# A change to a kernel

A Trainium2 kernel in Tile. Each change is traced through the code before it is run; then its result is given, and at the end why.

## The inputs

From the reference program:

~~~python
D_MODEL = 2048
BATCH = 1
SEQ = 256
DEPTH = 1
NSA_HEADS = 8
NSA_GROUPS = 2
NSA_HPG = NSA_HEADS // NSA_GROUPS
NSA_HD = 128
CMP_LEN = 32
CMP_STRIDE = 16
CMP_HID = 256
SLC_LEN = 64
SLC_TOPK = 16
WINDOW = 512
Q_BLOCK = 128
ML_HEADS = 4
ML_DQK = 128
ML_DV = 256
ML_CHUNK = 64
ML_CONV = 4
D_FF = 5632
FFN_CONV = 3
ALPHA = (2 * DEPTH) ** 0.25
BETA = (8 * DEPTH) ** -0.25
LN_EPS = 1e-5
NEG_INF = -1e30
IN_SIZES = (NSA_HEADS * NSA_HD, 3 * 2 * NSA_GROUPS * NSA_HD, 3 * NSA_HEADS,
            2 * ML_HEADS * ML_DQK, ML_HEADS * ML_DV, 2 * ML_HEADS, ML_HEADS * ML_DV, 2 * D_MODEL)
IN_COLS = (NSA_HEADS * NSA_HD + 3 * 2 * NSA_GROUPS * NSA_HD + 3 * NSA_HEADS
           + 2 * ML_HEADS * ML_DQK + ML_HEADS * ML_DV + 2 * ML_HEADS + ML_HEADS * ML_DV + 2 * D_MODEL)
kernel_name = "nsa_mlstm_convffn_hybrid"
_drawn_inputs = setup_inputs
def setup_inputs(seed: int = 0) -> dict:
    key = jax.random.key(seed)
    ks = jax.random.split(key, 24)
    def nrm(k, shape, scale):
        return jax.random.normal(k, shape, jnp.float32) * scale
    d = D_MODEL
    ml_qk_w = 2 * ML_HEADS * ML_DQK
    f_bias = jnp.linspace(3.0, 6.0, ML_HEADS)[None, :] + nrm(ks[9], (DEPTH, ML_HEADS), 0.1)
    i_bias = nrm(ks[10], (DEPTH, ML_HEADS), 0.1)
    return {
        "x": nrm(ks[0], (BATCH, SEQ, d), 1.0),
        "c": nrm(ks[1], (BATCH, d), 1.0),
        "w_ada": nrm(ks[2], (DEPTH, d, 6 * d), d ** -0.5),
        "b_ada": nrm(ks[3], (DEPTH, 6 * d), 0.01),
        "w_in": nrm(ks[4], (DEPTH, d, IN_COLS), d ** -0.5),
        "cmp_pe": nrm(ks[5], (DEPTH, 2, CMP_LEN, NSA_HD), 0.02),
        "cmp_w1": nrm(ks[6], (DEPTH, 2, CMP_LEN * NSA_HD, CMP_HID), (CMP_LEN * NSA_HD) ** -0.5),
        "cmp_w2": nrm(ks[7], (DEPTH, 2, CMP_HID, NSA_HD), CMP_HID ** -0.5),
        "ml_conv_w": nrm(ks[8], (DEPTH, ML_CONV, ml_qk_w), ML_CONV ** -0.5),
        "ml_conv_b": nrm(ks[11], (DEPTH, ml_qk_w), 0.01),
        "ml_gate_b": jnp.concatenate([i_bias, f_bias], axis=-1),
        "ml_norm_g": 1.0 + nrm(ks[12], (DEPTH, ML_HEADS * ML_DV), 0.02),
        "w_br_nsa": nrm(ks[13], (DEPTH, NSA_HEADS * NSA_HD, d), (NSA_HEADS * NSA_HD) ** -0.5),
        "w_br_ml": nrm(ks[14], (DEPTH, ML_HEADS * ML_DV, d), (ML_HEADS * ML_DV) ** -0.5),
        "w_o": nrm(ks[15], (DEPTH, d, d), BETA * d ** -0.5),
        "w_up": nrm(ks[16], (DEPTH, d, 2 * D_FF), d ** -0.5),
        "ffn_conv_w": nrm(ks[17], (DEPTH, FFN_CONV, D_FF), FFN_CONV ** -0.5),
        "ffn_conv_b": nrm(ks[18], (DEPTH, D_FF), 0.01),
        "w_down": nrm(ks[19], (DEPTH, D_FF, d), BETA * D_FF ** -0.5),
        "ln_g": 1.0 + nrm(ks[20], (DEPTH, 2, d), 0.02),
        "ln_b": nrm(ks[21], (DEPTH, 2, d), 0.01),
    }
def setup_inputs(seed=0):
    import zlib
    import numpy as np
    out = dict(_drawn_inputs(seed))
    spreads = {}
    factors = {'b_ada': 6.782,
     'cmp_pe': 198.59,
     'ml_conv_b': 23.334,
     'ml_norm_g': 92.963,
     'ffn_conv_b': 22.893,
     'ln_b': 3.865}
    for name, (base, spread) in spreads.items():
        noise = np.random.default_rng([zlib.crc32(name.encode()), seed]).standard_normal(out[name].shape)
        drawn = base * np.exp(spread * noise) if base else spread * noise
        out[name] = __import__('jax').numpy.asarray(drawn.astype(out[name].dtype))
    for name, factor in factors.items():
        out[name] = (out[name] * factor).astype(out[name].dtype)
    return out
~~~

## The kernel

This version passes the check below. Parts that the changes do not touch are left out, as marked.

~~~python
from contextlib import ExitStack
import concourse.bass as bass
import concourse.tile as tile
from concourse import mybir
from concourse._compat import with_exitstack
F32 = mybir.dt.float32
F32R = mybir.dt.float32r
AF = mybir.ActivationFunctionType
ALU = mybir.AluOpType
AX = mybir.AxisListType
PSUM = bass.MemoryType.PSUM
P = 128
S = 256
D = 2048
KD = D // P
H, G, HPG, HD = 8, 2, 4, 128
NCMP = 15
CMP_LEN, CMP_STRIDE = 32, 16
MH, MDV = 4, 256
DFF = 5632
KF = DFF // P
# ... lines 22 to 28 left out
GROUPS = (3, 6, 7)
# ... lines 30 to 36 left out
RATES = (1.0, 0.75, 0.55)
# ... lines 38 to 41 left out
OFFB, OFFA, OFFN = (16, 48), 48, 64
# ... lines 43 to 48 left out
AW = 392
A_MO, A_G, A_IF, A_V, A_MV = 0, 1024, 1048, 1056, 1568
# ... lines 51 to 57 left out
def order_b(gi):
    kn = GROUPS[gi]
    held, free = range(2 * HELD), range(2 * HELD, 2 * HELD + 8)
    if gi:
        parts = [(ks, g) for ks in STEPS[gi - 1] for g in ((free, held) if ks[-1] == kn - 1 and gi == 1 else (held, free))]
    else:
        parts = [([k], g) for ks in ((0, 1), (2,)) for g in (free, held) for k in ks]
    return [(b, ks) for ks, g in parts for b in g] + [(b, range(kn)) for b in range(16, NBLK)]
@with_exitstack
def build(ctx: ExitStack, tc: tile.TileContext, d, out, dbg=None):
# ... lines 68 to 74 left out
    psm = ctx.enter_context(tc.tile_pool(name="psm", bufs=4, space=PSUM))
# ... lines 76 to 78 left out
    nc.sync.dma_start(head, d["head"])
    epsc = p0.tile([P, 1], F32, name="epsc")
    nc.vector.memset(epsc, EPS)
    modc = p0.tile([P, 6, KD], F32, name="modc")
    parts = p0.tile([P, 2, KD, 2], F32, name="parts")
    st0 = p0.tile([P, 4, 6], F32, name="st_0", tag="st", bufs=2)
    xt = p0.tile([P, 2, D], F32, name="xt", tag="t16")
    ident = head[:, R_ID:R_ID + P]
    upper = cst[:, C_U:C_U + P]
    ones = cst[:, C_ONE:C_ONE + 1].to_broadcast([P, P])
# ... lines 89 to 94 stand in the diff
        return pool.tile([P, 512], dt, name=name, tag="b")
    def load(src, after=None):
        n = src.shape[-1]
        t = wp.tile([P, 1024], F32, name="w", tag="w", bufs=WB[0])
        ins = nc.sync.dma_start(t[:, :n], src)
# ... lines 100 to 107 left out
    def halves(off):
        return [wp.tile([P, 1024 + OFFN], F32R, name=nm, tag=nm, bufs=b)[:, off:off + 1024]
                for nm, b in (("wh", WB[1]), ("wl", WB[2]))]
    def load_split(src, off=0, t=None, after=None, n0=None):
        n = src.shape[-1]
        if t is None:
            t = load(src)
        wh, wl = halves(off)
        hi = nc.scalar.copy(wh[:, :n], t[:, :n])
        while moved:
            behind(moved.pop(0)(), hi)
        lows.append(nc.vector.tensor_sub(wl[:, :n], t[:, :n], wh[:, :n]))
        if after:
            behind(lows[-1], after)
        while added and n0 not in AHEAD[7]:
            behind(lows[-1], added.pop())
        pairs[n0] = hi, lows[-1]
        while slow:
            behind(slow.pop(), lows[-1])
# ... lines 127 to 129 left out
        if n0 == AHEADMOD and blocks:
            behind(blocks[0], hi)
        if fresh:
            fresh[1] -= 1
            if fresh[1] < 0:
                behind(hi, fresh[0])
                fresh.clear()
        return wh, wl
    def split_into(t, hi, lo):
        nc.scalar.copy(hi, t)
# ... lines 140 to 150 stand in the diff
    def rstd_steps(var, out_ap, n, nm, after=None):
        t = p0.tile([P, 3, 8], F32, name="rs_" + nm, tag="rs", bufs=4)
        v, s, q = t[:, 0, :n], t[:, 1, :n], t[:, 2, :n]
        root = nc.scalar.activation(s, var, AF.Sqrt, bias=epsc)
        if after:
            behind(root, after)
        nc.vector.tensor_scalar(v, var, EPS, -0.5, op0=ALU.add, op1=ALU.mult)
        yield
        nc.vector.reciprocal(s, s)
        yield
        if n == 1:
            nc.vector.scalar_tensor_tensor(q, s, v, s, op0=ALU.mult, op1=ALU.mult)
# ... lines 163 to 166 left out
        nc.vector.scalar_tensor_tensor(out_ap, q, 1.5, s, op0=ALU.add, op1=ALU.mult)
        yield
    def rstd(var, out_ap, n, nm, after=None):
        for _ in rstd_steps(var, out_ap, n, nm, after):
# ... lines 171 to 175 left out
    for m in (1, 4):
        nc.vector.tensor_scalar(bada[:, m, :], bada[:, m, :], 1.0, None, op0=ALU.add)
    crow = p0.tile([P, D], F32, name="crow")
    for i in range(4):
        ps = bank(psm, "ps_c")
        for j in range(4):
            nc.tensor.transpose(ps[:, j * P:(j + 1) * P], cs[:, 4 * i + j:4 * i + j + 1].to_broadcast([P, P]),
# ... lines 183 to 221 left out
    def ada_cols(m, n, k0, k1, then=None):
        one = ring and ring[0] is not None
# ... lines 224 to 254 left out
    class Ticker:
        def __init__(self):
            self.q, self.credit, self.late = [], 0.0, []
        def add(self, g, front=False):
# ... lines 259 to 289 left out
    pg = gst.enter_context(tc.tile_pool(name="pg", bufs=1))
    def big(name, offset=0):
        t = p0.tile([P, 2 * KD * S + OFFN], F32R, name=name, tag="hT")[:, offset:offset + 2 * KD * S]
        return t.rearrange("p (k a b) -> p k a b", k=KD, a=2)
    hT = big("hT")
    nT = pg.tile([P, KD, S], F32, name="nT", tag="u16")
    def ln_stats(src, nm):
        st = p0.tile([P, 4, 6], F32, name="st_" + nm, tag="st", bufs=2)
        for c in range(4):
            nc.vector.bn_stats(st[:, c, :], src[:, c * 512:(c + 1) * 512])
        return ln_aggr(st, nm)
    def nmr(mv):
        nc.vector.tensor_scalar(mv[:, 1:2], mv[:, 0:1], mv[:, 2:3], -1.0, op0=ALU.mult, op1=ALU.mult)
    def ln_start(st, nm):
        mv = p0.tile([P, 3], F32, name="mv_" + nm, tag="mv", bufs=4)
        nc.vector.bn_aggr(mv[:, 0:2], st)
        steps = rstd_steps(mv[:, 1:2], mv[:, 2:3], 1, nm)
        next(steps)
        return mv, steps
    def ln_aggr(st, nm):
        mv, steps = ln_start(st, nm)
# ... lines 311 to 314 left out
    def normalise(t, c):
        v = xt[:, t, c * 512:(c + 1) * 512]
        nc.scalar.activation(v, v, AF.Identity, bias=mvx[t][:, 1:2], scale=mvx[t][:, 2:3])
    psx = {}
    def turn(p, t):
        if p not in psx:
            psx[p] = bank(psa, "ps_nT")
        for i in range(2):
            k = 2 * p + i
            nc.tensor.transpose(psx[p][:, (2 * i + t) * P:(2 * i + t + 1) * P],
                                xt[:, t, k * P:(k + 1) * P], ident)
    def turned(p):
        if p == 0:
            return nc.scalar.copy(nT[:, 1, :], psx.pop(p)[:, S:])
        return nc.scalar.copy(nT[:, 2 * p:2 * p + 2, :], psx.pop(p).rearrange("p (a b) -> p a b", a=2))
    psb = {}
    def idle(n, w, z):
        ps = bank(psm, "ps_i")
        for i in range(n):
            tc.keep_in_program_order(nc.tensor.matmul(ps, w, z, start=True, stop=True))
    def modulate_in(k0, k1):
        tmp = t2([P, 2, S], "hm")[:, :k1 - k0, :]
        for k in range(k0, k1):
            blocks.append(nc.scalar.activation(tmp[:, k - k0, :], nT[:, k, :], AF.Identity,
                                               bias=modc[:, 0, k:k + 1], scale=modc[:, 1, k:k + 1]))
        fresh[:] = [nc.scalar.copy(hT[:, k0:k1, 0, :], tmp), 3 if k0 == FIRST2 else 2]
        xlows.append(lambda: nc.vector.tensor_sub(hT[:, k0:k1, 1, :], tmp, hT[:, k0:k1, 0, :]))
    def modulate_one(k, src):
        tmp = t2([P, S], "hm1")
        for o in (hT[:, k, 0, :], tmp):
            nc.scalar.activation(o, src, AF.Identity, bias=modc[:, 0, k:k + 1], scale=modc[:, 1, k:k + 1])
        return lambda: nc.vector.tensor_sub(hT[:, k, 1, :], tmp, hT[:, k, 0, :])
    ready = [FIRST]
    def ada_mod(k0, k1):
        while k0 < k1:
            k = min(k0 + 2, k1)
            yield from ada_cols(0, 2, k0, k, lambda k0=k0, k=k: (modulate_in(k0, k), ready.append(k)))
            k0 = k
# ... lines 353 to 355 left out
    pa = ast.enter_context(tc.tile_pool(name="pa", bufs=1))
    accQ = pa.tile([P, H, S], F32, name="accQ")
    accM = pa.tile([P, 8, S], F32, name="accM", tag="m8")
    early = [t.rearrange("p a b -> p (a b)") for t in (accQ, accM)]
# ... lines 360 to 363 left out
    def one_mod(k, low=lambda f: f()):
        yield from ada_cols(0, 2, k, k + 1, lambda: (low(modulate_one(k, nT[:, k, :])), ready.append(k + 1)))
    first, second, third = ada_cols(0, 2, 0, 1), one_mod(1, later.append), one_mod(2, later.append)
    splits = [halves(OFFB[i % 2]) for i in range(4)]
    begun = [None] * 5
    for j in range(HELD, HELD + 4):
        psb[j] = bank(psm, "ps_b")
    def high(n):
        nc.scalar.copy(splits[n][0], begun[n])
    def low(n):
        lows.append(nc.vector.tensor_sub(splits[n][1], begun[n], splits[n][0]))
# ... lines 375 to 381 stand in the diff
        for t in range(2):
            for c in (0, 1024):
                nc.sync.dma_start(xt[:, t, c:c + 1024], d["x"][t * P:(t + 1) * P, c:c + 1024])
        todo = [next(first) for _ in range(4)]
# ... lines 386 to 392 left out
        for t in range(2):
            st = p0.tile([P, 4, 6], F32, name="st_x%d" % t, tag="st", bufs=2)
            for c in range(4):
                nc.vector.bn_stats(st[:, c, :], xt[:, t, c * 512:(c + 1) * 512])
# ... lines 397 to 403 left out
            mvx.append(mv)
            steps.append(g)
# ... lines 406 to 473 left out
    accC = pa.tile([P, 4, S], F32, name="accC", tag="c4")
    KT = pa.tile([P, G, 2, 2, P], F32, name="KT")
# ... lines 476 to 479 left out
    def conv():
        for b in range(8):
            cw = lambda j: prm[:, R_CW + 4 * b + j:R_CW + 4 * b + j + 1]
# ... lines 483 to 485 left out
            for j in (2, 1, 0):
                sh = 3 - j
# ... lines 488 to 494 left out
    def compress():
# ... lines 496 to 498 left out
        for kv in range(2):
# ... lines 500 to 509 left out
            for i in range(8):
                t = load(d["cmp_w1"][kv * 8 + i])
                for l in range(4):
                    mm(ps[32 * l:32 * l + 32, :256],
# ... lines 514 to 519 left out
            for ho in range(2):
                mm(ps[:, ho * 32:(ho + 1) * 32], hp[:, ho * P:(ho + 1) * P], sel4, True, True)
            if kv:
                gt = t2([P, 4, 3, 16], "gT1")
                nc.scalar.activation(gt, ps[:, :64].rearrange("p (a n) -> p a n", a=4)[:, :, None, :]
                                     .to_broadcast([P, 4, 3, 16]), AF.Gelu_apprx_tanh)
            else:
                gt = pa.tile([P, 2, 32], F32, name="gT0")
                nc.scalar.activation(gt, ps[:, :64].rearrange("p (a b) -> p a b", a=2), AF.Gelu_apprx_tanh)
            gTs.append(gt)
        ps = bank(psa, "ps_kc")
        for ho in range(2):
            mm(ps[:, :32], w2t[:, 0, ho, :], gTs[0][:, ho, :], ho == 0, ho == 1)
        nc.vector.tensor_copy(kcT[:, :, :16], ps[:, :32].rearrange("p (a b) -> p a b", a=2))
        ps = bank(psa, "ps_vc")
        for g in range(2):
            for ho in range(2):
                mm(ps[:48, g * P:(g + 1) * P],
                   gTs[1][:, 2 * ho + g].rearrange("p a n -> p (a n)"), w2t[:, 1, ho, :],
                   ho == 0, ho == 1)
        src = ps[:48, :2 * P].rearrange("p (a b) -> p a b", a=2)
        nc.scalar.copy(vcm, src)
# ... lines 542 to 553 stand in the diff
    gsig = pa.tile([P, 2, 24], F32, name="gsig")
    gview = gsig.rearrange("p t (h b) -> p t h b", b=3)
    so = projA[:, :, A_MO:A_MO + 1024]
    gb = pa.tile([P, 8], F32, name="gb")
    def load_rest():
        msk = t2([P, P], "msk")
        for ins in (nc.sync.dma_start(gb, d["ml_gate_b"][0:1, :].to_broadcast([P, 8])),
# ... lines 561 to 570 left out
    def gate_steps(Pk, nTr):
        mT, Pc = t2([4, S], "mT"), t2([P, 2, H, 16], "Pc")
        Pf = Pc.rearrange("p t h n -> p (t h) n")
        nc.gpsimd.memset(nTr[0:32].bitcast(F32), 0.0)
        nc.vector.tensor_tensor(gif, projA[:, :, A_IF:A_IF + 8], gb[:, None, :].to_broadcast([P, 2, 8]),
                                op=ALU.add)
        nc.vector.tensor_scalar(mn, gif[:, :, 4:8], 0.0, None, op0=ALU.min)
        nc.vector.scalar_tensor_tensor(lf, gif[:, :, 4:8], -1.0, gif[:, :, 4:8], op0=ALU.mult, op1=ALU.min)
# ... lines 579 to 584 left out
        ps = bank(psa, "ps_sT")
# ... lines 586 to 591 left out
        ps = bank(psa, "ps_F")
# ... lines 593 to 598 left out
        ps = bank(psa, "ps_uT")
# ... lines 600 to 605 left out
        ps = bank(psa, "ps_mc")
# ... lines 607 to 610 left out
        for a, b, n in ((0, 0, S), (S, P, P)):
            hi, m = nTr[0:4, a:a + n], mT[:, b:b + n]
# ... lines 613 to 615 left out
        ps = bank(psa, "ps_sc")
# ... lines 617 to 635 left out
    tiles = [0]
    def stream(src, width, per, off=0):
        for i in range(src.shape[0]):
# ... lines 639 to 641 left out
            if n > 4:
                t = load(cut, wide[-1] if ring else None)
                wh, wl = load_split(cut, off[i % 2], t, lows[-1] if n < 7 else None, n)
            else:
                wh, wl = splits[n]
# ... lines 647 to 659 left out
    k0 = 0
    for gi, kn in enumerate(GROUPS):
# ... lines 662 to 665 left out
        rate = None
        comp = []
        def work():
# ... lines 669 to 671 left out
            pace = next(r for n, r in PACE if tiles[0] <= n)
            tk.tick((rate or pace) if nxt or c < 3 else GR2)
# ... lines 674 to 676 left out
        first, lag = {}, []
        def catch_up():
            for args in lag:
                mm(*args)
            lag.clear()
        for b, ks in order_b(gi):
            j = b // 2
            if j not in psb:
                psb[j] = bank(psa if j < HELD else psm, "ps_b")
            ps = psb[j]
            whole = j < HELD
            shared = j < HELD + 4
            for k in ks:
                need(k0 + k)
                wh, wl = next(wb)
                o = ps[:, (b % 2) * S:(b % 2 + 1) * S]
                opening = k == 0 and (not shared or b % 2 == 0 and (not whole or gi == 0))
                new = first.setdefault(k, tiles[0]) == tiles[0]
                if tiles[0] <= 5:
                    continue
                end = k == kn - 1 and (not shared or b % 2 == 1 and not (whole and nxt))
                if not new:
# ... lines 699 to 713 stand in the diff
                    nc.scalar.copy(dst, src)
                else:
                    ins = nc.vector.tensor_add(dst, src, dst)
                    if gi == 1 and b in SLOW:
                        slow.append(ins)
                if not nxt and b == 3:
                    ring.clear()
                    rate = GR1
                    comp.append(compress())
                    tk.add(ada_cols(3, 2, 0, KD))
                if not nxt and b == NBLK - 1:
                    conv()
        for c in range(6):
            pss = [bank(psm, "ps_a%d" % t) for t in range(2)]
            aw = AW if c < 4 else 512
            for k in range(k0, k0 + kn):
                need(k)
                wh, wl = next(wa if c < 4 else wv)
                if k or c:
                    for t in range(2):
                        mm_a(pss[t][:, :aw], hT, k, t, wh, wl, k == k0, k == k0 + kn - 1)
# ... lines 735 to 741 stand in the diff
                dst, src = projA[:, t, c * AW:(c + 1) * AW], pss[t][:, :aw]
                if c >= 4:
                    dst = mv1[:, t, 2 * c - 8:2 * c - 6, :MDV]
                    src = src.rearrange("p (h v) -> p h v", v=MDV)
                if gi == 0:
                    moved.append(lambda dst=dst, src=src: nc.scalar.copy(dst, src))
                else:
                    nc.vector.tensor_add(dst, src, dst)
# ... lines 750 to 754 left out
                    nTr = pa.tile([36, 384], F32R, name="nTr", tag="xe")
                    steps = gate_steps(Pk, nTr)
                    next(steps)
        k0 += kn
    dump("hT", hT.bitcast(F32))
    dump("accC", accC)
    dump("accQ", accQ)
    dump("projA", projA)
    def rows_gen(w, i0, tiles, xT, nm):
        pss = [bank(psm, "ps_%s%d" % (nm, t)) for t in range(2)]
        for i in range(tiles):
            wh, wl = load_split(w[i0 + i])
            for j in range(2):
                k = 2 * i + j
                for t in range(2):
                    mm_a(pss[t], xT, k, t, wh[:, j * 512:(j + 1) * 512], wl[:, j * 512:(j + 1) * 512],
                         k == 0, k == 2 * tiles - 1)
            yield
        yield pss
    def rows(w, i0, tiles, xT, rate, nm):
        for pss in rows_gen(w, i0, tiles, xT, nm):
            if pss is None:
                tk.tick(rate)
        return pss
    gates0 = pg.tile([P, OFFN + 2 * NU0 * 512], F32, name="gates0", tag="gates0")[:, OFFN:]
    gates0 = gates0.rearrange("p (u t n) -> p u t n", u=NU0, t=2)
    held = {}
    def fill_gen():
        for u in range(NU0 + NU1):
            for pss in rows_gen(d["w_mg"], u * 8, 8, hT, "mg"):
                if pss is None:
                    yield
            if u < NU0:
                for t in range(2):
                    nc.scalar.copy(gates0[:, u, t, :], pss[t])
            else:
                held[u] = pss
    filler = fill_gen()
    def fill(n, rate=RATES[0]):
        for _ in range(n):
            if next(filler, 1) is None:
                tk.tick(rate)
    y_nsaT = pg.tile([P, H, 2, S], F32R, name="y_nsaT", tag="u16")
    y_mlT = p0.tile([P, 8, 2, S], F32R, name="y_mlT", tag="t16")
    nev = [0]
    marks = {}
    def evac(dst, src):
        nev[0] += 1
        if nev[0] % NEV:
            return nc.scalar.copy(dst, src)
        nc.vector.tensor_copy(dst, src)
    def nsa_probs(g, t):
        Pt = []
        l8 = pa.tile([P, 4, 2], F32, name="l8", tag="l8", bufs=2)
        nm = pa.tile([P, 4, 2], F32, name="nm", tag="nm", bufs=2)
# ... lines 810 to 861 left out
    def nsa_out(g, t, Pt):
# ... lines 863 to 885 left out
        src = psy.rearrange("p (h k) -> p h k", h=HPG)
        hi = y_nsaT[:, g * HPG:(g + 1) * HPG, 0, t * P:(t + 1) * P]
# ... lines 888 to 892 left out
        ps = bank(psa, "ps_w")
# ... lines 894 to 899 left out
        ps = bank(psa, "ps_S")
# ... lines 901 to 935 left out
    def ml_out(h):
        ps = bank(psa, "ps_yT")
# ... lines 938 to 941 left out
        for c in range(2):
            ng = prm[:, R_NG + 2 * h + c:R_NG + 2 * h + c + 1]
            src, hi = ps[:, c * S:(c + 1) * S], y_mlT[:, 2 * h + c, 0, :]
# ... lines 945 to 998 left out
    def turn_merged(c, tmps):
        for t in range(2):
            ps = bank(psa, "ps_mT")
            for i in range(4):
                nc.tensor.transpose(ps[:, i * P:(i + 1) * P], tmps[t][:, i * P:(i + 1) * P], ident)
            src = ps.rearrange("p (i s) -> p i s", i=4)
            hi, lo = [mgT[:, 4 * c:4 * c + 4, h, t * P:(t + 1) * P] for h in range(2)]
            nc.scalar.copy(hi, src)
            nc.vector.tensor_sub(lo, src, hi)
    def sigmoids(dst, src):
        for t in range(2):
            ins = nc.scalar.activation(dst[t], src[t], AF.Sigmoid)
            if dst[t] is src[t]:
                behind(ins, marks["last"])
        return dst
    def gate_tiles():
        return [pm.tile([P, 512], F32, name="gt", tag="gt", bufs=6) for _ in range(2)]
    for u in held:
        held[u] = sigmoids(gate_tiles(), held[u])
    turn_late = None
    for c in MORD:
        both = []
        for kind, yT in ((1, y_mlT), (0, y_nsaT)):
            u = 2 * c + kind
            if u < NU0:
                gt = [gates0[:, u, t, :] for t in range(2)]
                sigmoids(gt, gt)
            elif u in held:
                gt = held[u]
            else:
                gt = gate_tiles()
                sigmoids(gt, rows(d["w_mg"], u * 8, 8, hT, RATES[1], "mg"))
            pss = rows(d["w_br"], u * 4, 4, yT, RATES[1], "br")
            for t in range(2):
                nc.vector.tensor_mul(gt[t], pss[t], gt[t])
            if turn_late:
                turn_late()
                turn_late = None
            both.append(gt)
        for t in range(2):
            nc.vector.tensor_add(both[0][t], both[0][t], both[1][t])
        turn_late = lambda c=c, tmps=both[0]: turn_merged(c, tmps)
# ... lines 1041 to 1046 left out
    def load_ln(dst, i):
        nc.sync.dma_start(dst[:, 0, :], d["ln_g"][i:i + 1, :].to_broadcast([P, D]))
        nc.sync.dma_start(dst[:, 1, :], d["ln_b"][i:i + 1, :].to_broadcast([P, D]))
    stats = []
    def residual_steps(ps, t, c0, cn, grow, first, st):
        z = xz[:, t, c0:c0 + cn]
        tmp = ps[:, :cn]
        if grow is not None:
            tmp = t2([P, 512], "zt")[:, :cn]
            nc.vector.tensor_mul(tmp, ps[:, :cn], grow[:, c0:c0 + cn])
            yield
        if first:
            nc.vector.scalar_tensor_tensor(z, z, ALPHA, tmp, op0=ALU.mult, op1=ALU.add)
        else:
            nc.vector.tensor_add(z, z, tmp)
        yield
        if st is not None:
            for c in range(c0, c0 + cn, 256):
                stats.append(nc.vector.bn_stats(st[t][:, c // 256, :], xz[:, t, c:c + 256]))
# ... lines 1066 to 1068 left out
    def proj_rows(xT, kn, w, base, grow, first, st, hold, rate, nm, hooks=()):
        n = 0
        hooks = dict(hooks)
        for c in range(3 if hold else 4):
            pss = [bank(psm, "ps_%s%d" % (nm, t)) for t in range(2)]
            for i in range(kn // 2):
                wh, wl = load_split(w[base + n])
                n += 1
                for j in range(2):
                    k = 2 * i + j
                    for t in range(2):
                        mm_a(pss[t], xT, k, t, wh[:, j * 512:(j + 1) * 512],
                             wl[:, j * 512:(j + 1) * 512], k == 0, k == kn - 1)
                tk.tick(rate)
                if n in hooks:
                    hooks[n]()
            for t in range(2):
                residual(pss[t], t, c * 512, 512, grow, first, st)
        if not hold:
            return None
        later, fins = [], []
        for c in range(2):
            c0 = 1536 + 256 * c
            pss = [bank(psm, "ps_%s%d" % (nm, t)) for t in range(2)]
            for k0 in range(0, kn, 4):
                m = min(4, kn - k0)
                keep = hold(c, k0, m)
                if keep:
                    t_ = load(w[base + n])
# ... lines 1098 to 1105 stand in the diff
                    else:
                        split_into(v, wh, wl)
                else:
                    wh, wl = load_split(w[base + n], OFFA)
                    wh, wl = (x[:, :m * 256].rearrange("p (k n) -> p k n", k=m) for x in (wh, wl))
                n += 1
                tk.tick(rate)
                for t in range(2):
                    part = [lambda t=t, j=j, ps=pss[t], k=k0 + j, wh=wh, wl=wl:
                            mm_a(ps[:, :256], xT, k, t, wh[:, j], wl[:, j], k == 0, k == kn - 1)
                            for j in range(m)]
                    if keep and t == 1:
                        later += part
                    else:
                        for f in part:
                            f()
            gate = None if keep and not first else grow
            fin = residual_steps(pss[1], 1, c0, 256, gate, first, st)
            residual(pss[0], 0, c0, 256, gate, first, st)
            marks["res%d" % c] = stats[-1]
            if keep:
                fins.append(fin)
# ... lines 1128 to 1132 left out
    def scaled(mv, t, c, lg):
        z = xz[:, t, c * 1024:(c + 1) * 1024]
        nc.vector.scalar_tensor_tensor(z, z, mv[:, 0:1], lg[:, c * 1024:(c + 1) * 1024],
                                       op0=ALU.subtract, op1=ALU.mult)
    def shifted(mv, t, c0, c1, lb, acc=None):
        z = xz[:, t, c0:c1]
        nc.vector.scalar_tensor_tensor(z, z, mv[:, 2:3], lb[:, c0:c1], op0=ALU.mult, op1=ALU.add,
                                       accum_out=acc)
# ... lines 1141 to 1163 left out
    n2 = pg.tile([P, OFFN + 2 * D], F32, name="n2", tag="gates0")[:, OFFN:]
    n2 = n2.rearrange("p (t n) -> p t n", t=2)
    h2T = big("h2T")
# ... lines 1167 to 1178 left out
    def second_stats(t, parts):
# ... lines 1180 to 1183 left out
        else:
            nc.vector.tensor_reduce(s1, sq[:, 0:4], axis=AX.X, op=ALU.add)
        nc.vector.tensor_scalar(dm, s1, 1.0 / D, m0, op0=ALU.mult, op1=ALU.add)
        nc.vector.tensor_scalar(m[:, 0:1], s1, 1.0 / D, None, op0=ALU.mult)
# ... lines 1188 to 1191 left out
        else:
            nc.vector.tensor_reduce(s2, sq[:, 4:8], axis=AX.X, op=ALU.add)
        nc.vector.scalar_tensor_tensor(m[:, 1:2], s2, 1.0 / D, dm, op0=ALU.mult, op1=ALU.subtract)
# ... lines 1195 to 1199 left out
    def second_norm(t, c0, c1):
        m = mv2[t]
        z, o = xz[:, t, c0:c1], n2[:, t, c0:c1]
        if t == 0:
            nc.scalar.activation(o, z, AF.Identity, bias=m[:, 1:2], scale=m[:, 2:3])
        else:
            nc.vector.tensor_scalar(o, z, m[:, 0:1], m[:, 2:3], op0=ALU.subtract, op1=ALU.mult)
    psn, psu, tmps, ews = {}, {}, {}, []
    acc = [bank(psm, "ps_u%d" % t) for t in range(2)]
    raws = [load(d["w_up"][i]) for i in range(6)]
    def early_split(after=None):
        n = len(ews)
        ews.append(load_split(d["w_up"][n], t=raws[n] if n < 6 else None, after=after))
    def exact(q, t, i):
        k = 4 * q + i
        mm(acc[t], tmps[q, t][:, i, :], raws[k // 2][:, k % 2 * 512:(k % 2 + 1) * 512], k == 0, False)
    def turn2(q, t):
        psn[q, t] = bank(psa, "ps_n2")
        for i in range(4):
            k = 4 * q + i
            nc.tensor.transpose(psn[q, t][:, i * P:(i + 1) * P], n2[:, t, k * P:(k + 1) * P], ident)
    def modulated(q, t, engine, ks=range(4)):
        if (q, t) not in tmps:
            tmps[q, t] = t2([P, 4, P], "hm")
        for i in ks:
            k = 4 * q + i
            x, o = psn[q, t][:, i * P:(i + 1) * P], tmps[q, t][:, i, :]
            if engine is nc.vector:
                nc.vector.tensor_scalar(o, x, modc[:, 4, k:k + 1], modc[:, 3, k:k + 1], op0=ALU.mult, op1=ALU.add)
            else:
                nc.scalar.activation(o, x, AF.Identity, bias=modc[:, 3, k:k + 1], scale=modc[:, 4, k:k + 1])
    def part(q, t, a):
        return h2T[:, 4 * q:4 * q + 4, a, t * P:(t + 1) * P]
    def high_part(q, t):
        nc.scalar.copy(part(q, t, 0), tmps[q, t])
    def low_part(q, t):
        nc.vector.tensor_sub(part(q, t, 1), tmps.pop((q, t)), part(q, t, 0))
    def products(q, t, lo, ks=range(4)):
        for k in [4 * q + i for i in ks]:
            wh, wl = [w[:, k % 2 * 512:(k % 2 + 1) * 512] for w in ews[k // 2]]
            x = h2T[:, k, lo, t * P:(t + 1) * P]
            if lo:
                mm(acc[t], x, wh, False, k == KD - 1)
            else:
                mm(acc[t], x, wh, k == 0, False)
                mm(acc[t], x, wl, False, False)
    for i in range(4):
        early_split(marks["res0"] if i > 1 else None)
    with tc.manual_schedule(engines={mybir.EngineType.DVE, mybir.EngineType.Activation, mybir.EngineType.PE}):
# ... lines 1249 to 1344 left out
    dump("h2T", h2T.bitcast(F32))
    mst.close()
    gst.close()
    pf = ctx.enter_context(tc.tile_pool(name="pf", bufs=1))
    KH = KF // 2
    uTt = pf.tile([P, KH, 2, S], F32R, name="uTt")
# ... lines 1351 to 1353 left out
    hold2 = pf.tile([P, KH - KD, 2, 256], F32R, name="hold2")
    ffn = pf.tile([P, R_FN], F32, name="ffn")
    nc.sync.dma_start(ffn, d["ffn"])
    def up(j):
        if j < 2:
            ps = bank(psm, "ps_up")
# ... lines 1360 to 1366 stand in the diff
                for hf in range(2):
                    wh, wl = load_split(d["w_up"][j * 4 + b * 2 + hf], OFFB[hf])
                    for k in range(8):
                        mm_b(ps[:, b * S:(b + 1) * S], wh, wl, k, h2T, hf * 8 + k, hf == 0 and k == 0,
                             hf == 1 and k == 7)
                    tk.tick(UR)
        a, gate = ps[:, :S], ps[:, S:]
# ... lines 1374 to 1388 stand in the diff
    for j in (2, 0, 1, *range(3, KH)):
        up(j)
        if j == 2:
            for c in range(2):
                tk.add(ada_rows(5, g2, c))
    tk.drain()
    load_ln(lnr2, 1)
    proj_rows(uTt, KH, d["w_down"], 0, g2, True, None, None, 0, "d")
    for j in range(KH, KF):
# ... lines 1398 to 1405 left out
    fin, = proj_rows(uTt, KH, d["w_down"], NDOWN, g2, False, st3, hold, 0, "d")
    lg, lb = lnr2[:, 0, :], lnr2[:, 1, :]
    def store(t, c0, c1):
        nc.sync.dma_start(out[t * P:(t + 1) * P, c0:c1], xz[:, t, c0:c1])
    with tc.manual_schedule(engines={mybir.EngineType.DVE, mybir.EngineType.Activation, mybir.EngineType.PE}):
# ... lines 1411 to 1418 left out
        for c0, c1 in ((0, 1024), (1024, 1536), (1536, D)):
            shifted(mv, 0, c0, c1, lb)
            store(0, c0, c1)
        pso = [bank(psa, "ps_z%d" % i) for i in range(2)]
        for i in range(2):
            mm(pso[i], ident, xz[:, 1, i * 512:(i + 1) * 512], True, False)
# ... lines 1425 to 1429 left out
        nc.vector.tensor_scalar(dg[0], ident, dm[:, 0:1], None, op0=ALU.mult)
        for i in (1, 0):
            mm(pso[i], dg[0], lg[:, i * 512:(i + 1) * 512], False, not i)
# ... lines 1433 to 1436 left out
        nc.scalar.activation(dg[1], ident, AF.Identity, scale=dm[:, 1:2])
        mm(pso[1], dg[1], lb[:, 512:1024], False, True)
        for c0, c1 in ((1024, 1536), (1536, D)):
            shifted(mv, 1, c0, c1, lb)
            store(1, c0, c1)
        nc.vector.scalar_tensor_tensor(xz[:, 1, 0:512], pso[0], mv[:, 2:3], lb[:, 0:512],
                                       op0=ALU.mult, op1=ALU.add)
# ... lines 1444 to 1456 stand in the diff
def _pack_b(w, kn):
    K, N = w.shape
    a = w.reshape(K // (P * kn), kn, P, N // P, P)
    return a.transpose(3, 0, 2, 1, 4)
def _pack_u(w, cw, per):
    import numpy as np
    K, N = w.shape
    a = w.reshape(K // P, P, N // cw, cw).transpose(2, 0, 1, 3).reshape(-1, per, P, cw)
    return np.ascontiguousarray(a.transpose(0, 2, 1, 3)).reshape(-1, P, per * cw)
def _pack_a(w, cw):
    import numpy as np
    K, N = w.shape
    a = w.reshape(K // (2 * P), 2, P, N // cw, cw).transpose(3, 0, 2, 1, 4)
    return np.ascontiguousarray(a).reshape(N // cw * (K // (2 * P)), P, 2 * cw)
def pack(inputs):
    import numpy as np
    f = {k: np.asarray(v) for k, v in inputs.items()}
    r = {}
    r["x"] = np.ascontiguousarray(f["x"][0])
    i = np.arange(P)
    e = np.zeros((P, R_HEAD), np.float32)
    e[:, R_ID:R_ID + P] = np.eye(P)
    e[:, R_C:R_C + KD] = f["c"][0].reshape(KD, P).T
    e[:, R_BADA:R_BADA + 96] = f["b_ada"][0].reshape(96, P).T
    r["head"] = e
    c = q = np.zeros((P, R_N), np.float32)
# ... lines 1483 to 1486 left out
    for t in range(2):
        ok = (CMP_STRIDE * n[None, :] + CMP_LEN - 1 <= (t * P + i)[:, None]) & (n[None, :] < NCMP)
        c[:, C_CADD + 16 * t:C_CADD + 16 * t + 16] = np.where(ok, 0.0, NEG)
        c[:, C_C01 + 16 * t:C_C01 + 16 * t + 16] = ok
    c[:, C_SEL:C_SEL + 32] = (i % 32)[:, None] == np.arange(32)[None, :]
    q[:, R_CW:R_CW + 32] = f["ml_conv_w"][0].reshape(4, 8, P).transpose(2, 1, 0).reshape(P, 32)
    q[:, R_CB:R_CB + 8] = f["ml_conv_b"][0].reshape(8, P).T
    fc = np.zeros((P, R_FN), np.float32)
    fc[:, :R_FB] = f["ffn_conv_w"][0].reshape(3, KF, P).transpose(2, 1, 0).reshape(P, 3 * KF)
    fc[:, R_FB:] = f["ffn_conv_b"][0].reshape(KF, P).T
    r["ffn"] = fc
    q[:, R_PE:R_PE + 64] = f["cmp_pe"][0].transpose(2, 0, 1).reshape(P, 64)
    q[:, R_NG:R_NG + 8] = f["ml_norm_g"][0].reshape(8, P).T
# ... lines 1500 to 1503 left out
    wa = np.ascontiguousarray(f["w_ada"][0].T).reshape(6 * KD, P, 2, 1024)
    r["w_ada"] = np.ascontiguousarray(wa.transpose(0, 2, 1, 3)).reshape(12 * KD, P, 1024)
    w = f["w_in"][0]
    kv = lambda br, k, g: w[:, 1024 + ((br * 2 + k) * 2 + g) * P:1024 + ((br * 2 + k) * 2 + g + 1) * P]
    bc = [kv(0, 0, 0), kv(0, 0, 1), kv(0, 1, 0), kv(0, 1, 1),
          kv(1, 0, 0), kv(2, 0, 0), kv(1, 0, 1), kv(2, 0, 1), w[:, :1024], w[:, 2584:3608]]
    bc = np.concatenate(bc, 1)
    ac = np.concatenate([w[:, 4640:5664], w[:, 2560:2584], w[:, 4632:4640], kv(1, 1, 0), kv(1, 1, 1),
                         kv(2, 1, 0), kv(2, 1, 1), w[:, 3608:4632]], 1)
    tb, ta, tv = [], [], []
    k0 = 0
    for gi, kn in enumerate(GROUPS):
        rows = slice(k0 * P, (k0 + kn) * P)
# ... lines 1517 to 1538 stand in the diff
    return {k: np.ascontiguousarray(v) for k, v in r.items()}
def kernel(**inputs):
    import numpy as _np
    import concourse.bacc as _bacc
    import concourse.tile as _tile
# ... lines 1544 to 1547 left out
    for name, a in pack(inputs).items():
        arrays["in_%s_dram" % name] = a
        args[name] = nc.dram_tensor("in_%s_dram" % name, a.shape, _mybir.dt.from_np(a.dtype),
                                    kind="ExternalInput").ap()
    o = nc.dram_tensor("out_0_dram", (S, D), _mybir.dt.float32, kind="ExternalOutput").ap()
# ... lines 1553 to 1555 left out
    return r.results[0]["out_0_dram"].reshape(1, S, D)
~~~

## The check

Each version is built for the chip and then run in the instruction-level simulator with its race detector on. The run must end, and the outputs must be finite and agree with the reference within bounds. A version can fail by a data race, a semaphore race, a deadlock, NaN or inf, wrong values, a read of memory that it has not written, or a refusal by the build. The simulator fills memory that was never written with NaN and refuses most reads of bytes that still belong to an earlier tile. Tile gives a tile its slot at its first write; tiles of one tag take their slots in the order in which the code first writes them, while other ready work may be reordered; a deadlock over slots is found when the kernel is built.

## Change 1, to the kernel above

~~~diff
--- before.py
+++ after.py
@@ -89,6 +89,8 @@
     sel4 = cst[:, C_SEL:C_SEL + 32]
     def mm(o, lhsT, rhs, start, stop):
         nc.tensor.matmul(o, lhsT, rhs, start=start, stop=stop)
+    def turns(ap):
+        return ap.rearrange("p (a b) -> p b a", a=2)
     def t2(shape, name, dt=F32):
         return p0.tile(shape, dt, name=name, tag="t2", bufs=NT2)
     def bank(pool, name, dt=F32):
@@ -140,11 +142,13 @@
         nc.vector.tensor_sub(lo, t, hi)
     def mm_b(ps, wh, wl, i, xt, k, start, stop):
         a, b = wh[:, i * P:(i + 1) * P], wl[:, i * P:(i + 1) * P]
-        mm(ps, a, xt[:, k, 0, :], start, False)
-        mm(ps, a, xt[:, k, 1, :], False, False)
-        mm(ps, b, xt[:, k, 0, :], False, stop)
+        xh, xl = [turns(xt[:, k, x, :]) for x in range(2)]
+        mm(ps, a, xh, start, False)
+        mm(ps, a, xl, False, False)
+        mm(ps, b, xh, False, stop)
     def mm_a(ps, xt, k, t, wh, wl, start, stop):
         xh, xl = xt[:, k, 0, t * P:(t + 1) * P], xt[:, k, 1, t * P:(t + 1) * P]
+        wh, wl = turns(wh), turns(wl)
         mm(ps, xh, wh, start, False)
         mm(ps, xh, wl, False, False)
         mm(ps, xl, wh, False, stop)
@@ -375,7 +379,7 @@
     def opened(n, k, b0, w, x, end=False):
         for i in range(8):
             b = b0 + i
-            mm(psb[b // 2][:, (b % 2) * S:(b % 2 + 1) * S], splits[n][w][:, i * P:(i + 1) * P], hT[:, k, x, :],
+            mm(psb[b // 2][:, (b % 2) * S:(b % 2 + 1) * S], splits[n][w][:, i * P:(i + 1) * P], turns(hT[:, k, x, :]),
                not (k or w or x or b % 2), end and b % 2 == 1)
     idle(NIDLE[0], zr[:, :P], zr)
     with tc.manual_schedule(engines={mybir.EngineType.DVE, mybir.EngineType.Activation, mybir.EngineType.PE}):
@@ -542,12 +546,14 @@
         nc.vector.tensor_sub(vcm[32:48], src[32:48], vcm[32:48])
     def dest_b(i):
         if i < 2:
-            return accC[:, 2 * i:2 * i + 2, :], None
-        if i < 4:
-            return KT[:, i - 2].rearrange("p t w k -> p w t k"), "kt"
-        if i < 8:
-            return accQ[:, 2 * i - 8:2 * i - 6, :], None
-        return accM[:, 2 * i - 16:2 * i - 14, :], None
+            dst = accC[:, 2 * i:2 * i + 2, :]
+        elif i < 4:
+            return KT[:, i - 2].rearrange("p t w k -> p w t k")
+        elif i < 8:
+            dst = accQ[:, 2 * i - 8:2 * i - 6, :]
+        else:
+            dst = accM[:, 2 * i - 16:2 * i - 14, :]
+        return dst.rearrange("p a (t k) -> p a t k", t=2)
     adaB = p0.tile([P, 2, D], F32, name="adaB", tag="t16")
     ring += [t[:, i, :] for i in range(2) for t in (adaA, adaB)]
     cyclic.append(1)
@@ -699,15 +705,13 @@
                     catch_up()
                     mm_b(o, wh, wl, 0, hT, k0 + k, opening, end)
                 else:
-                    mm(o, wh, hT[:, k0 + k, 0, :], opening, False)
-                    mm(o, wl, hT[:, k0 + k, 0, :], False, False)
-                    lag.append((o, wh, hT[:, k0 + k, 1, :], False, end))
+                    mm(o, wh, turns(hT[:, k0 + k, 0, :]), opening, False)
+                    mm(o, wl, turns(hT[:, k0 + k, 0, :]), False, False)
+                    lag.append((o, wh, turns(hT[:, k0 + k, 1, :]), False, end))
             if b % 2 == 1 and ks[-1] == kn - 1 and not (whole and nxt):
                 catch_up()
                 del psb[j]
-                dst, kind = dest_b(b // 2)
-                src = (ps.rearrange("p (w t k) -> p w t k", w=2, t=2) if kind
-                       else ps.rearrange("p (a b) -> p a b", a=2))
+                dst, src = dest_b(b // 2), ps.rearrange("p (a k t) -> p a t k", a=2, t=2)
                 if gi == 0:
                     moved.append(lambda dst=dst, src=src: nc.scalar.copy(dst, src))
                 elif whole:
@@ -735,7 +739,7 @@
                 else:
                     for x, w in ((0, wh), (1, wh), (0, wl)):
                         for t in range(2):
-                            mm(pss[t][:, :aw], hT[:, k, x, t * P:(t + 1) * P], w, not x and w is wh, False)
+                            mm(pss[t][:, :aw], hT[:, k, x, t * P:(t + 1) * P], turns(w), not x and w is wh, False)
                 if not nxt and c in (3, 4) and (k - k0) % 3 == 2:
                     next(steps)
             for t in range(2):
@@ -1098,8 +1102,9 @@
                     wh, wl = keep
                     v = t_[:, :m * 256].rearrange("p (k n) -> p k n", k=m)
                     if not first:
-                        nc.vector.tensor_mul(v, v, grow[:, c0:c0 + 256].rearrange(
-                            "p (o n) -> p o n", o=1).to_broadcast([P, m, 256]))
+                        vv = v.rearrange("p k (a b) -> p k a b", a=2)
+                        nc.vector.tensor_mul(vv, vv, grow[:, c0:c0 + 256].rearrange(
+                            "p (o b a) -> p o a b", o=1, a=2).to_broadcast([P, m, 2, P]))
                     if isinstance(wh, Chunks):
                         for j in range(m):
                             split_into(v[:, j], wh[:, j], wl[:, j])
@@ -1360,7 +1365,8 @@
             for t in range(2):
                 for b in range(2):
                     c = (2 * b + j) * P
-                    nc.tensor.transpose(ps[:, b * S + t * P:b * S + (t + 1) * P], ub[t][:, c:c + P], ident)
+                    nc.tensor.transpose(ps[:, b * S:(b + 1) * S].rearrange("p (k t) -> p t k", t=2)[:, t],
+                                        ub[t][:, c:c + P], ident)
         else:
             ps = bank(psm, "ps_up")
             for b in range(2):
@@ -1374,15 +1380,18 @@
         fw = lambda i: ffn[:, 3 * j + i:3 * j + i + 1]
         av = t2([P, S], "av")
         nc.scalar.activation(av, a, AF.Identity, bias=ffn[:, R_FB + j:R_FB + j + 1], scale=fw(2))
+        aa, vv = [x.rearrange("p (k t) -> p t k", t=2) for x in (a, av)]
         for i in (1, 0):
             sh = 2 - i
-            nc.vector.scalar_tensor_tensor(av[:, sh:], a[:, :S - sh], fw(i), av[:, sh:],
+            nc.vector.scalar_tensor_tensor(av[:, 2 * sh:], a[:, :S - 2 * sh], fw(i), av[:, 2 * sh:],
+                                           op0=ALU.mult, op1=ALU.add)
+            nc.vector.scalar_tensor_tensor(vv[:, 1, :sh], aa[:, 0, P - sh:], fw(i), vv[:, 1, :sh],
                                            op0=ALU.mult, op1=ALU.add)
         nc.scalar.activation(av, av, AF.Silu)
         nc.vector.tensor_mul(av, av, gate)
-        u = uTt[:, j % KH]
-        nc.scalar.copy(u[:, 0, :], av)
-        nc.vector.tensor_sub(u[:, 1, :], av, u[:, 0, :])
+        hi, lo = [uTt[:, j % KH, x, :].rearrange("p (t k) -> p t k", t=2) for x in range(2)]
+        nc.scalar.copy(hi, vv)
+        nc.vector.tensor_sub(lo, vv, hi)
     ub = [t2([P, 512], "ub") for _ in range(2)]
     nc.scalar.copy(ub[0], acc[0])
     nc.scalar.copy(ub[1], acc[1])
@@ -1444,13 +1453,16 @@
         store(1, 0, 512)
         nc.scalar.activation(xz[:, 1, 512:1024], pso[1], AF.Identity, scale=mv[:, 2:3])
         store(1, 512, 1024)
+def _even_odd(w, cw):
+    K, N = w.shape
+    return w.reshape(K, N // cw, cw // 2, 2).swapaxes(2, 3).reshape(K, N)
 def _pack_rows(w):
     import numpy as np
     K = w.shape[0]
-    r = [_pack_a(w[:, :1536], 512)]
+    r = [_pack_a(_even_odd(w[:, :1536], 512), 512)]
     kp = -(-K // 512) * 512
     t = np.zeros((kp, 512), w.dtype)
-    t[:K] = w[:, 1536:]
+    t[:K] = _even_odd(w[:, 1536:], 256)
     t = t.reshape(kp // 512, 4, P, 2, 256).transpose(3, 0, 2, 1, 4)
     r.append(np.ascontiguousarray(t).reshape(-1, P, 1024))
     return np.concatenate(r)
@@ -1517,22 +1529,22 @@
         u = bc[rows].reshape(kn, P, NBLK, P)
         u = np.stack([u[k, :, b, :] for b, ks in order_b(gi) for k in ks]).reshape(-1, 8, P, P)
         tb.append(np.ascontiguousarray(u.transpose(0, 2, 1, 3)).reshape(-1, P, 1024))
-        ta.append(_pack_u(ac[rows, :A_MV], AW, 2))
-        tv.append(_pack_u(ac[rows, A_MV:], 512, 2))
+        ta.append(_pack_u(_even_odd(ac[rows, :A_MV], AW), AW, 2))
+        tv.append(_pack_u(_even_odd(ac[rows, A_MV:], 512), 512, 2))
         k0 += kn
     r["w_in_b"] = np.concatenate(tb)
     r["w_in_a"] = np.concatenate(ta)
     r["w_in_v"] = np.concatenate(tv)
-    mg = [_pack_a(m, 512).reshape(4, 8, P, 1024) for m in (w[:, 5664:7712], w[:, 7712:])]
+    mg = [_pack_a(_even_odd(m, 512), 512).reshape(4, 8, P, 1024) for m in (w[:, 5664:7712], w[:, 7712:])]
     r["w_mg"] = np.stack(mg, 1).reshape(64, P, 1024)
-    br = [_pack_a(f[m][0], 512).reshape(4, 4, P, 1024) for m in ("w_br_nsa", "w_br_ml")]
+    br = [_pack_a(_even_odd(f[m][0], 512), 512).reshape(4, 4, P, 1024) for m in ("w_br_nsa", "w_br_ml")]
     r["w_br"] = np.stack(br, 1).reshape(32, P, 1024)
     r["w_o"] = _pack_rows(f["w_o"][0])
     up = f["w_up"][0]
     r["w_up"] = np.stack([_pack_b(up[:, :DFF], 8), _pack_b(up[:, DFF:], 8)], 1).reshape(KF * 4, P, 1024)
     r["w_up"][:8] = _pack_a(np.concatenate([up[:, c:c + 2 * P] for c in (0, DFF)], 1), 512)
     dn = f["w_down"][0]
-    r["w_down"] = np.concatenate([_pack_a(dn[:DFF // 2], 512), _pack_rows(dn[DFF // 2:])])
+    r["w_down"] = np.concatenate([_pack_a(_even_odd(dn[:DFF // 2], 512), 512), _pack_rows(dn[DFF // 2:])])
     w1 = f["cmp_w1"][0].reshape(2, 8, 4, P, 256)
     r["cmp_w1"] = w1.transpose(0, 1, 3, 2, 4).reshape(16, P, 1024)
     r["cmp_w2"] = f["cmp_w2"][0].reshape(2, 2, P, P).transpose(2, 0, 1, 3).reshape(P, 512)
~~~

### Trace

1. The hunks, in order.
 - New helper `turns`, a view [P, 2b] -> [P, b, 2].
 - `mm_b` turns its moving operand `xt`. `mm_a` turns its moving operands `wh`, `wl`.
 - `opened` turns `hT`.
 - `dest_b` returns one 4-D view and no kind.
 - The b loop turns `hT` in its direct matmuls and reads `ps` as `(a k t)`.
 - The k = 0, c = 0 branch turns `w`.
 - The held-weight multiply uses a permuted `grow`.
 - `up` writes its transposes at step 2, splits each convolution tap in two, and stores `uTt` through permuted views.
 - The host adds `_even_odd` on `w_o`, `w_down`, `w_in_a`, `w_in_v`, `w_mg` and `w_br`.
 - No pool, tag, bank count or semaphore changes.

2. What does `turns` stream? For 256 columns, a=2 and b=128, so streamed element 2b+a is column 128a+b. The order is 0, 128, 1, 129, ..., 127, 255. Both counts stay within one row of the tile, so partitions still come from dim 0. The output has the same 256 columns, so it stays within half a bank. For AW = 392 the pair is b=196, and 196·2 = 392. The operand is SBUF F32R with an element step of 128, 196 or 256, which fits the 16-bit step field. The Trainium skill names no contiguity requirement for correctness of a moving read, only speed costs.

3. Weights side: does the host order invert this? `_even_odd(w, cw)` reshapes to (cw/2, 2) and swaps, so position a·cw/2+b holds original column 2b+a. `turns` reads position a·cw/2+b at stream index 2b+a. PSUM column 2b+a is therefore original column 2b+a, and the output is natural. For cw=512, stream index 0 is original 0, index 1 is position 256 holding original 1, and index 511 is position 511 holding original 511. This works only if each `mm_a` call has exactly the packed width.

4. Widths per caller.
 - The c loop, c<4: `wa` at AW. The host applies `_even_odd(ac[rows, :A_MV], AW)`, and 1568/392 = 4 exactly. For c=4,5, `wv` at 512 over 1024 columns, packed with 512.
 - The first product (k=0, c=0) skips `mm_a` and calls `turns(w)`. The test `w is wh` still compares the untouched names, so the start flag is set for x=0 and `wh` only.
 - `rows_gen`: slices of 512 from `w_mg` and `w_br`, both packed at 512.
 - `proj_rows`, first chunks: slices of 512. `_pack_rows` covers 1536 columns at 512, and the un-held `w_down` half covers 2048 at 512.
 - Last two chunks: `wh[:, j]` is 256 wide, and `t[:K] = _even_odd(w[:, 1536:], 256)` matches. `_pack_a` then cuts on cw=512 and the tail on 256, so no permutation crosses a cut.

5. Is any permuted array consumed without turning, or the reverse? `w_up[:8]` is packed without `_even_odd`, and `exact` and `products` call `mm` directly with `raws` and `ews`. `w_up` beyond that and `w_in_b` are stationary operands of `mm_b`, where only the tokens are turned. `w_ada` and `cmp_w1` are left alone, and the printed `compress` calls `mm`. Both families are consistent. Lines 386 to 473 and 1249 to 1344 are left out, so other products there cannot be read.

6. Tokens side: the bank `psb[j]`. Column (b%2)·256 + 2k + t holds token 128t+k. Contributions come from `opened` (turned), `mm_b` (turned), and the direct pair plus `lag` (all three turned). Do all writers of one bank agree for tile 0, a middle tile and the last? Tiles 0 to 4 skip through `if tiles[0] <= 5: continue`, with `opened` doing the printed early work. After them, a k goes through the else branch plus `catch_up` in the first tile of its group that holds it, and through `mm_b` in later tiles. All use the same order. The start and end conditions are unchanged, and an opening matmul still covers the same columns, so the has_written bits behave as before.

7. Evacuation. `src = ps.rearrange("p (a k t) -> p a t k", a=2, t=2)` gives k=128 and element [a,t,k] at 256a+2k+t: token 128t+k of block a. Destinations: accC, accQ and accM as [P,2,2,128] with natural tokens, and KT with `"p t w k -> p w t k"`, where a plays w, as the former `(w t k)` did. Shapes agree. `tensor_add(dst, src, dst)` has one PSUM input. Reads at step 2 of fp32 words are element aligned. Three free dims are within the ISA's 4-D layout. The accumulators are natural again, so `conv`, `compress` and attention need no change.

8. `vv` in the held branch. `v` position a·128+b is original column 2b+a. `grow` column 2b+a is taken to [o,a,b] by `"p (o b a) -> p o a b"`, with sizes 1, 2, 128, then broadcast to [P, m, 2, P]. Position [k,a,b] is thus scaled by grow[c0+2b+a]. At b=127, a=1 that is column 255 on both sides. The splits that follow copy this order. `Chunks` is defined in left-out lines; its `[:, j]` already served as an operand of `mm_a` and `split_into`.

9. `up`, banks. For j ≥ 2, each `mm_b` fills b·256+2k+t. For j<2, the transpose writes view `[:, t]` of `(k t) -> t k`: columns b·256+t, +2, ..., 128 elements of 4 bytes. Does the pairing hazard of transposes apply? The Trainium skill's PSUM page limits it to 1- or 2-byte elements. `ub` and `ps` are F32, and a strided output sets bits only on its own columns. The t=1 transpose clears bits but not the t=0 data. That leaves the same layout as for the other j.

10. The convolution. Token s needs a[s-sh].
 - For k ≥ sh, column 2k+t takes column 2(k-sh)+t, which is `av[:, 2*sh:]` with `a[:, :S-2*sh]`. For sh=1 this is 254 elements, for sh=2 it is 252.
 - For t=1, k<sh, the source is token 128+k-sh, so t=0 and k'=128-sh+k, which is `aa[:, 0, P - sh:]`. For sh=2, k=0 the source is token 126; for k=1 it is 127.
 - For t=0, k<sh nothing is added: the zero boundary.

 Do the two instructions overlap? The first writes columns from 2sh. The second writes 1 (sh=1) or 1 and 3 (sh=2), below 2sh. Between taps, columns are reread on the same engine. Plain queue order would not make that safe, but these are tracked tile accesses, and Tile places the waits. `fw(i)` is a [P,1] fp32 scalar in SBUF, and `aa` is the only PSUM input.

11. After Silu, `av` and `gate` share the interleaved order, so the product is elementwise right. `vv` [t,k] is read at 2k+t; `hi` and `lo` view `uTt` as `(t k)`. Token 128t+k lands at its natural place, and `mm_a` slices `t*P:(t+1)*P` correctly. `vv` is a view of `av`, first written by the activation, so nothing unwritten is read. The `t2` tag sees the same allocations in the same order, and no slot cycle is added.

12. Weighing. No printed pair disagrees on order. The riskiest new accesses are the boundary tap `vv[:, 1, :sh]` from `aa[:, 0, P - sh:]`, closed by the index run in step 10, and the tail scaling, closed by `"p (o b a) -> p o a b"`. What remains is a raw matmul on `hT` in left-out lines, or a builder rule on turned F32R operands; no printed line shows either. The forecast is a pass.

Verdict before the run: it passes the check (chance of passing: 85 in 100).

### Result

The version passed the check. It also gave the right result on a Trainium2 chip.

## Why change 1 passed

A near version was refused by the build:

~~~text
AssertionError: matmul: the stationary operand (lhsT) lowers to [[8256, 128], [1, 64], [128, 2]], which must be a [K, M] pattern with exactly one free dimension (got 3 dims including the partition dim); slice or rearrange lhsT so its free dims merge (the compiler back end: "RHS AP can only have one free dimension")
  line 1570, in kernel: build(tc, args, o)
  line 748, in build: mm(pss[t][:, :aw], tokens(hT, k, x, t), turns(w), not x and w is wh, False)
  line 92, in mm: nc.tensor.matmul(o, lhsT, rhs, start=start, stop=stop)
~~~

From that version to this one (the hunks that bear on the fault; 10 others are left out):

~~~diff
--- before.py
+++ after.py
@@ -93,6 +92,4 @@
     def turns(ap):
         return ap.rearrange("p (a b) -> p b a", a=2)
-    def tokens(xt, k, x, t):
-        return xt[:, k, x, :].rearrange("p (a t b) -> p t b a", a=2, t=2)[:, t]
     def t2(shape, name, dt=F32):
         return p0.tile(shape, dt, name=name, tag="t2", bufs=NT2)
@@ -150,13 +147,10 @@
         mm(ps, a, xl, False, False)
         mm(ps, b, xh, False, stop)
-    def mm_a(ps, xh, xl, wh, wl, start, stop):
+    def mm_a(ps, xt, k, t, wh, wl, start, stop):
+        xh, xl = xt[:, k, 0, t * P:(t + 1) * P], xt[:, k, 1, t * P:(t + 1) * P]
         wh, wl = turns(wh), turns(wl)
         mm(ps, xh, wh, start, False)
         mm(ps, xh, wl, False, False)
         mm(ps, xl, wh, False, stop)
-    def plain(xt, k, t):
-        return [xt[:, k, x, t * P:(t + 1) * P] for x in range(2)]
-    def turned_back(xt, k, t):
-        return [tokens(xt, k, x, t) for x in range(2)]
     def rstd_steps(var, out_ap, n, nm, after=None):
         t = p0.tile([P, 3, 8], F32, name="rs_" + nm, tag="rs", bufs=4)
@@ -742,9 +736,9 @@
                 if k or c:
                     for t in range(2):
-                        mm_a(pss[t][:, :aw], *turned_back(hT, k, t), wh, wl, k == k0, k == k0 + kn - 1)
+                        mm_a(pss[t][:, :aw], hT, k, t, wh, wl, k == k0, k == k0 + kn - 1)
                 else:
                     for x, w in ((0, wh), (1, wh), (0, wl)):
                         for t in range(2):
-                            mm(pss[t][:, :aw], tokens(hT, k, x, t), turns(w), not x and w is wh, False)
+                            mm(pss[t][:, :aw], hT[:, k, x, t * P:(t + 1) * P], turns(w), not x and w is wh, False)
                 if not nxt and c in (3, 4) and (k - k0) % 3 == 2:
                     next(steps)
@@ -792,5 +786,5 @@
     def fill_gen():
         for u in range(NU0 + NU1):
-            for pss in rows_gen(d["w_mg"], u * 8, 8, hT, "mg", turned_back):
+            for pss in rows_gen(d["w_mg"], u * 8, 8, hT, "mg"):
                 if pss is None:
                     yield
@@ -1038,5 +1032,5 @@
             else:
                 gt = gate_tiles()
-                sigmoids(gt, rows(d["w_mg"], u * 8, 8, hT, RATES[1], "mg", turned_back))
+                sigmoids(gt, rows(d["w_mg"], u * 8, 8, hT, RATES[1], "mg"))
             pss = rows(d["w_br"], u * 4, 4, yT, RATES[1], "br")
             for t in range(2):
@@ -1224,10 +1218,10 @@
     def exact(q, t, i):
         k = 4 * q + i
-        mm(acc[t], turns(tmps[q, t][:, i, :]), raws[k // 2][:, k % 2 * 512:(k % 2 + 1) * 512], k == 0, False)
+        mm(acc[t], tmps[q, t][:, i, :], raws[k // 2][:, k % 2 * 512:(k % 2 + 1) * 512], k == 0, False)
     def turn2(q, t):
         psn[q, t] = bank(psa, "ps_n2")
         for i in range(4):
             k = 4 * q + i
-            nc.tensor.transpose(psn[q, t][:, i * P:(i + 1) * P], n2[:, t, k * P:(k + 1) * P], evenodd)
+            nc.tensor.transpose(psn[q, t][:, i * P:(i + 1) * P], n2[:, t, k * P:(k + 1) * P], ident)
     def modulated(q, t, engine, ks=range(4)):
         if (q, t) not in tmps:
@@ -1241,15 +1235,13 @@
                 nc.scalar.activation(o, x, AF.Identity, bias=modc[:, 3, k:k + 1], scale=modc[:, 4, k:k + 1])
     def part(q, t, a):
-        return h2T[:, 4 * q:4 * q + 4, a, :].rearrange("p k (a t b) -> p t k a b", a=2, t=2)[:, t]
-    def pairwise(tmp):
-        return tmp.rearrange("p k (a b) -> p k a b", a=2)
+        return h2T[:, 4 * q:4 * q + 4, a, t * P:(t + 1) * P]
     def high_part(q, t):
-        nc.scalar.copy(part(q, t, 0), pairwise(tmps[q, t]))
+        nc.scalar.copy(part(q, t, 0), tmps[q, t])
     def low_part(q, t):
-        nc.vector.tensor_sub(part(q, t, 1), pairwise(tmps.pop((q, t))), part(q, t, 0))
+        nc.vector.tensor_sub(part(q, t, 1), tmps.pop((q, t)), part(q, t, 0))
     def products(q, t, lo, ks=range(4)):
         for k in [4 * q + i for i in ks]:
             wh, wl = [w[:, k % 2 * 512:(k % 2 + 1) * 512] for w in ews[k // 2]]
-            x = tokens(h2T, k, lo, t)
+            x = h2T[:, k, lo, t * P:(t + 1) * P]
             if lo:
                 mm(acc[t], x, wh, False, k == KD - 1)
~~~

The easiest place to break is where a product has to undo an order. Among the matmul operands, the change permutes only the moving ones: `turns(xt[:, k, x, :])` in `mm_b`, and `wh, wl = turns(wh), turns(wl)` in `mm_a`. The stationary token slices `xt[:, k, 0, t * P:(t + 1) * P]` stay plain, with one free dimension.

The near version kept `hT` in a permuted token order and undid it on the stationary side with `tokens(hT, k, x, t)`, which takes `"p (a t b) -> p t b a"`. That lowers to `[[8256, 128], [1, 64], [128, 2]]`. The builder's message states the rule: lhsT must have "exactly one free dimension". Its failing call has `turns(w)` as moving operand too, and the passing version builds with it.

Natural token order in `hT` needs the interleaving to be resolved elsewhere. `turns` on the moving side puts token 128t+k at column 2k+t. `ps.rearrange("p (a k t) -> p a t k", a=2, t=2)` restores it, and `up` does so when writing `uTt`. Host `_even_odd` at 392, 512 or 256 matches the width each `mm_a` call passes. The convolution's crossing from one half to the other is covered by `vv[:, 1, :sh]` with `aa[:, 0, P - sh:]`, which reads tokens 127, or 126 and 127.

The trace in hindsight. The forecast was right. Steps 3, 4, 7 and 10 decided it: the host permutation inverts, the widths match, the evacuation restores order and the boundary taps are exact. One gap: operand legality was tested for moving operands in step 2, but the one-free-dimension rule for the stationary operand was never applied; step 11 passes over the plain `t*P:(t+1)*P` slice for its values alone. The result settles the doubts left in steps 5, 8 and 12: the omitted products on `hT`, `Chunks`, and strided F32R moving operands. The chip run confirms them there as well.

To carry over. When a change permutes the order of matmul operands, check that every stationary operand still merges to one free dimension, and that each permuted moving operand is inverted by the host packing or the evacuation at the same width.
